# A change to a kernel

A Trainium2 kernel in raw Bass. Each change is traced through the code before it is run; then its result is given, and at the end why.

## The inputs

From the reference program:

~~~python
D_MODEL = 1024
BATCH = 1
SEQ = 256
DEPTH = 1
D_MIX = D_MODEL
POOL_WIDTH = D_MIX // 4
POOL_WINDOWS = (2, 4, 8, 16)
N_POOL_GROUPS = len(POOL_WINDOWS)
POOL_GROUP_DIM = POOL_WIDTH // N_POOL_GROUPS
SSD_WIDTH = D_MIX - POOL_WIDTH
SSD_HEAD_DIM = 64
SSD_HEADS = SSD_WIDTH // SSD_HEAD_DIM
SSD_GROUPS = 4
SSD_HEADS_PER_GROUP = SSD_HEADS // SSD_GROUPS
SSD_STATE = 128
SSD_CONV = 4
SSD_CHUNK = 128
SSD_CONV_DIM = SSD_WIDTH + 2 * SSD_GROUPS * SSD_STATE
IN_PROJ_DIM = POOL_WIDTH + SSD_WIDTH + SSD_CONV_DIM + SSD_HEADS
N_EXPERT_GROUPS = 4
EXPERTS_PER_GROUP = 8
N_EXPERTS = N_EXPERT_GROUPS * EXPERTS_PER_GROUP
TOP_K = 2
EXPERT_FF = 512
MOE_BLOCK = 128
NORM_EPS = 1e-6
MEM_LEN = 256
MLA_NOPE = 128
MLA_ROPE = 64
MLA_V = 128
MLA_HEADS = D_MODEL // MLA_V
MLA_KV_RANK = 256
GLA_HEADS = 4
GLA_DK = D_MODEL // 2 // GLA_HEADS
GLA_DV = D_MODEL // GLA_HEADS
GLA_GATE_RANK = 16
GLA_GATE_NORMALIZER = 16.0
GLA_CHUNK = 64
MEM_HEADS = 4
MEM_DQK = 64
N_BRANCHES = 3
def setup_inputs(seed=0):
    out = dict(first_inputs(seed))
    for name, value in second_inputs(seed + 1).items():
        if name != "x":
            out[name + "_2"] = value
    return out
def setup_inputs(seed=0):
    import zlib
    import numpy as np
    out = dict(_drawn_inputs(seed))
    spreads = {}
    factors = {'conv_b': 2.973,
     'b_group': 8.0,
     'b_router': 3.723,
     'g_mix_2': 3.92,
     'b_gate_2': 27.073,
     'g_ckv_2': 32.594,
     'g_q_nope_2': 35.291,
     'g_k_nope_2': 38.649,
     'g_q_rope_2': 53.38,
     'g_k_rope_2': 47.509,
     'b_gla_gate_2': 25.459,
     'g_gla_out_2': 72.471,
     'g_mem_2': 28.91,
     'g_q_mem_2': 28.091,
     'g_k_mem_2': 22.442,
     'g_ffn_2': 12.485}
    for name, (base, spread) in spreads.items():
        noise = np.random.default_rng([zlib.crc32(name.encode()), seed]).standard_normal(out[name].shape)
        drawn = base * np.exp(spread * noise) if base else spread * noise
        out[name] = __import__('jax').numpy.asarray(drawn.astype(out[name].dtype))
    for name, factor in factors.items():
        out[name] = (out[name] * factor).astype(out[name].dtype)
    return out
~~~

## The kernel

This version passes the check below. Parts that the changes do not touch are left out, as marked.

~~~python
from contextlib import ExitStack
import numpy as np
import concourse.bass as bass
from concourse import mybir
ALU = mybir.AluOpType
ACT = mybir.ActivationFunctionType
AX = mybir.AxisListType
F32 = mybir.dt.float32
F32R = mybir.dt.float32r
I32 = mybir.dt.int32
U32 = mybir.dt.uint32
P = 128
D = 1024
T = 256
TT = T // P
KD = D // P
EPS = 1e-6
POOL_W, SSD_W, HEADS, HD, GROUPS, STATE, CONV = 256, 768, 12, 64, 4, 128, 4
# ... lines 19 to 26 left out
MH, NOPE, ROPE, VD, KVR = 8, 128, 64, 128, 256
GH, DK, DV, GRANK = 4, 128, 256, 16
EH, EQ, EV = 4, 64, 256
# ... lines 30 to 34 left out
BIG = -1e30
ROWS = {}
# ... lines 37 to 53 left out
def constants():
# ... lines 55 to 64 left out
    causal = np.where(f <= p, 0.0, BIG)
# ... lines 66 to 100 left out
class PsumBanks:
# ... lines 102 to 106 left out
    def fill(self, pe, name, reader):
        n = len(self.order)
        if n >= 8:
            r, k = self.order[n - 8]
            pe.wait_ge(self.drained[r], k + 1)
        assert name not in self.by, name
        self.by[name] = (n % 8, reader, self.count[reader])
        self.order.append((reader, self.count[reader]))
        self.count[reader] += 1
        return self.banks[n % 8]
    def full(self, name, ins):
        ins.then_inc(self.filled[self.by[name][1]], 1)
    def wait_drained(self, pe, name):
        _, r, k = self.by[name]
        pe.wait_ge(self.drained[r], k + 1)
    def wait_filled(self, eng, name):
        _, r, k = self.by[name]
        eng.wait_ge(self.filled[r], k + 1)
    def read(self, eng, name, reader):
        b, r, k = self.by[name]
        assert r == reader and k == self.seen[reader], (name, r, k, self.seen[reader])
        eng.wait_ge(self.filled[r], k + 1)
        return self.banks[b]
    def release(self, name, ins, eng):
        _, r, k = self.by[name]
        self.seen[r] += 1
        ins.then_inc(self.drained[r], 1)
        eng.wait_ge(self.drained[r], k + 1)
class WeightRing:
    def __init__(self, ps, slots, landed):
        self.ps, self.slots, self.landed = ps, slots, landed
# ... lines 138 to 160 left out
def build(nc, a, out):
    ctx = ExitStack()
    with ctx:
        def sb(name, cols, dt=F32, parts=P):
# ... lines 165 to 172 left out
        def v3(ap, n):
            return ap.rearrange("p (a b) -> p a b", a=n)
        def over(ap, n, axis):
            x = ap.unsqueeze(axis)
            shape = list(x.shape)
            shape[axis] = n
            return x.to_broadcast(shape)
# ... lines 180 to 185 left out
        hT_sb, hT_r = twin("hT", KD * T)
# ... lines 187 to 189 left out
        fnw = sb("final_norm_rows", D)
# ... lines 191 to 194 left out
        small = sb("small", 1100)
        small_at = [0]
        def tiny(n, dt=F32):
            v = small[:, small_at[0]:small_at[0] + n]
            small_at[0] += n
            assert small_at[0] <= 1100, small_at
            return v if dt == F32 else v.bitcast(dt)
# ... lines 202 to 217 left out
        xn = v3(xn_f, TT)
# ... lines 219 to 258 left out
        acc = v3(acc_f, TT)
# ... lines 260 to 264 left out
        ysum, obr = v3(m2(TT * D), TT), v3(m2(TT * D), TT)
# ... lines 266 to 292 left out
        gates0 = v3(b2(TT * D), TT)
        kv = v3(b2(TT * MH * (NOPE + VD)), TT)
        qnT, qrT = v3(b2(MH * T), MH), v3(b2(4 * T), 4)
        knT, krT = v3(b2(MH * T), MH), b2(T)
        qsqs = [flat(qnT)[:, 0:QW], flat(knT)[:, 0:QW]]
        ksqs = [pr_f[:, 0:MH * NOPE], pT_f]
        ckT = v3(b2(2 * T), 2)
        ropeb = v3(b2(TT * MH * ROPE), TT)
        kr2 = v3(b2(TT * 2 * ROPE), TT)
        nsq = b2(MH * ROPE)
# ... lines 303 to 305 left out
        relu = [fnw[:, n * 2 * T:(n + 1) * 2 * T] for n in range(2)]
        hH, hL = (v3(v_, KD) for v_ in (vm_r[:, :], hT_r[:, :]))
        S = {}
        def ev(name):
            if name not in S:
                S[name] = sem(name)
            return S[name]
        ps = PsumBanks(banks, {r: ev(f"bank_filled_for_{r}") for r in ("dve", "act")},
                       {r: ev(f"bank_drained_by_{r}") for r in ("dve", "act")})
        ps2 = PsumBanks(banks, {r: ev(f"late_bank_filled_for_{r}") for r in ("dve", "act")},
                        {r: ev(f"late_bank_drained_by_{r}") for r in ("dve", "act")})
# ... lines 317 to 319 left out
        high_slots = [ring_mem_r[:, i * 4096:(i + 1) * 4096] for i in (4, 5)]
        ring2 = WeightRing(ps2, slots[:4], [ev(f"late_weights_landed_{i}") for i in range(4)])
        xw_landed = [ev(f"expert_weights_landed_{i}") for i in range(6)]
# ... lines 323 to 329 stand in the diff
        dtr, dta, dtv = (v3(tiny(TT * HEADS), TT) for _ in range(3))
        nega = tiny(HEADS)
        acs = v3(tiny(3 * HEADS), 3)
        eacs, dte = tiny(HEADS), tiny(HEADS)
        gss = tiny(TT * GROUPS)
        rb = tiny(EG + NE)
        lg = v3(tiny(TT * (EG + NE)), TT)
        gm, pg, gsm = tiny(TT), tiny(TT), tiny(TT)
        ohg = v3(tiny(TT * EG), TT)
        gtm = v3(tiny(TT * EG), TT)
        w8, oh1, oh2, t8 = (v3(tiny(TT * EPG), TT) for _ in range(4))
        v1, v2, e2, gate1, gate2 = (tiny(TT) for _ in range(5))
        route_area = area(acc_f[:, 0:D])
        wide = route_area(TT * NE)
        sel1, sel2, sel = (v3(route_area(TT * NE), TT) for _ in range(3))
# ... lines 345 to 347 left out
        dest = [tiny(TT) for _ in range(2)]
        be, slot_col = tiny(1), tiny(1)
        meta = tiny(P + 3, I32)
        in_last = tiny(1)
        npf, wrap = tiny(1), tiny(TT)
# ... lines 353 to 359 stand in the diff
        w_ada, w_in, w_out = a["w_ada"][0], a["w_in"][0], a["w_out"][0]
        w13, w2 = a["w13"][0], a["w2"][0]
        w_in2, w_ukv, w_mkv = a["w_in_2"][0], a["w_ukv_2"][0], a["w_mem_kv_2"][0]
        w_o2, w_up, w_down = a["w_o_2"][0], a["w_up_2"][0], a["w_down_2"][0]
        def cols_of(n, k=KD):
# ... lines 365 to 384 left out
        def _(pe):
            mm = nc.tensor.matmul
            def transposes(ps, name, reader, pieces):
                bank = ps.fill(pe, name, reader)
# ... lines 389 to 392 left out
            def all_channels(ps, name, src):
                for j in range(4):
# ... lines 395 to 404 stand in the diff
            def channels_out(ps, name, reader, lhs, w, col):
# ... lines 406 to 411 stand in the diff
            pe.wait_ge(ev("constants_loaded"), 16)
            pe.wait_ge(ev("param_rows_loaded"), 192)
            transposes(ps, "params", "dve", [(prm_rows[0:NROWS, 0:P], 0), (prm_rows[0:48, P:2 * P], NROWS)])
            def ada(n):
# ... lines 416 to 418 left out
                bank = ps.fill(pe, f"ada{n}", "act")
                for k in range(KD):
# ... lines 421 to 425 left out
            def ada_spread(n):
                ps.wait_drained(pe, f"ada{n}")
                bank = ps.fill(pe, f"adaT{n}", "dve")
# ... lines 429 to 437 left out
                if n:
                    ada_spread(n - 1)
# ... lines 440 to 447 stand in the diff
                channels_out(ps, f"xb{2 * (s_ - 2)}", "act", hT, w, 0)
                if s_ < 5:
                    channels_out(ps, f"xb{2 * (s_ - 2) + 1}", "act", hT, w, 256)
                    ring.last_use(f"xb{2 * (s_ - 2) + 1}")
                else:
                    bank = ps.fill(pe, "dt", "dve")
                    for t in range(TT):
                        for j in range(KD):
                            last = mm(bank[:, t * HEADS:(t + 1) * HEADS], hT[:, j, t * P:t * P + P],
                                      w[:, j, 256:256 + HEADS], start=(j == 0), stop=(j == KD - 1))
# ... lines 458 to 463 left out
            bank = ps.fill(pe, "z0", "act")
            for t in range(TT):
                for j in range(KD):
                    last = mm(bank[:, t * 256:t * 256 + 256], hT[:, j, t * P:t * P + P], w[:, j, 256:512],
                              start=(j == 0), stop=(j == KD - 1))
# ... lines 469 to 471 left out
            bank = ps.fill(pe, "acs", "dve")
# ... lines 473 to 501 left out
            def beside(step):
                for what, n, *t in BESIDE[step]:
# ... lines 504 to 507 left out
                    else:
                        t, part, width, col = (n, 0, 256, 0) if what == "mk" else (
# ... lines 510 to 537 left out
            for n in range(TT * GROUPS):
# ... lines 539 to 543 left out
                bank = ps.fill(pe, f"yd{n}", "dve")
# ... lines 545 to 549 left out
                if t:
                    bank = ps.fill(pe, f"yo{g}", "dve")
# ... lines 552 to 559 left out
            for n in range(2):
                w = cols_of(512)(ring.take(pe))
                tokens_out(ps, f"mix{n}", "dve", mixT, w, 512)
# ... lines 563 to 570 stand in the diff
            bank = ps.fill(pe, "rank", "dve")
            mm(bank[:, 0:NE], C["strict"], sel[:, 0, :], start=True, stop=True)
            mm(bank[:, NE:2 * NE], ones, sel[:, 0, :], start=True, stop=False)
# ... lines 574 to 578 left out
            bank = ps.fill(pe, "experts", "dve")
# ... lines 580 to 585 left out
            def gather(i):
                pe.wait_ge(ev("slots_picked"), i + 1)
                for k in range(KD):
                    dst = (gA, gB)[k // 4][:, (k % 4) * P:(k % 4) * P + P]
                    for t in range(TT):
                        last = mm(dst, xn[:, t, k * P:k * P + P], pick[:, t, :], start=(t == 0), stop=(t == TT - 1))
# ... lines 592 to 667 left out
            for b in range(2):
                for t in range(TT):
                    last = nc.tensor.transpose(tA[:, b * T + t * P:b * T + t * P + P],
                                               mk[:, t * EH * EQ + b * P:t * EH * EQ + b * P + P], ident)
# ... lines 672 to 674 left out
            def softmax_products(name, qs, ks, causal):
                bank = ps2.fill(pe, f"s_{name}", "dve")
                for t in range(TT):
                    at, w = ((0, P), (P, T))[t] if causal else (t * T, T)
# ... lines 679 to 682 left out
            def pieces(causal):
                return ((0, 0), (1, 0), (1, 1)) if causal else ((0, 0), (0, 1), (1, 0), (1, 1))
            def softmax_transposes(name, idx, causal):
                pe.wait_ge(ev("probs_ready"), idx + 1)
                transposes(ps2, f"pT_{name}", "act", [(pr[idx % 3][:, n * P:n * P + P], n * P)
# ... lines 688 to 707 stand in the diff
                ring2.last_use(f"gate{br}{n}t1")
            pe.wait_ge(ev("mem_keys_out"), 1)
# ... lines 710 to 717 stand in the diff
            for n in range(2):
                gate(2, n)
            pe.wait_ge(ev("mem_q_normed"), 1)
# ... lines 721 to 730 left out
            attention(EH, lambda h: ([qmT[64 * (h % 2):64 * (h % 2) + 64, h // 2, :]],
                                     [kmT[64 * (h % 2):64 * (h % 2) + 64, h // 2, :]]), 0,
                      lambda h: lambda k: vm[:, k, h * EV:h * EV + EV], EV, False,
                      [lambda nm=nm, b=b: gla_channels(nm, b) for nm in ("gq", "gk") for b in range(2)])
            w = cols_of(GRANK)(ring2.take(pe))
            bank = ps2.fill(pe, "ga", "act")
            for j in range(KD):
                last = mm(bank[0:GRANK, 0:T], w[:, j, :], hT[:, j, :], start=(j == 0), stop=(j == KD - 1))
# ... lines 739 to 751 left out
            def fill(lvl):
                for nm, n, t in FILLS[lvl]:
                    width = 320 if nm == "ckv" else 512
                    if t == 0:
                        taken[0] = cols_of(width)(ring2.take(pe))
                    bank = ps2.fill(pe, f"{nm}{n}t{t}", "act")
                    for j in range(KD):
                        last = mm(bank[:, 0:width], hT[:, j, t * P:t * P + P], taken[0][:, j, :], start=(j == 0),
                                  stop=(j == KD - 1))
                    ps2.full(f"{nm}{n}t{t}", last)
                    if t:
                        ring2.last_use(f"{nm}{n}t1")
# ... lines 764 to 828 left out
            def mla_args(h):
                lo = 64 * (h % 2)
                return ([qnT[:, h, :], qrT[lo:lo + 64, h // 2, :]], [knT[:, h, :], krT[lo:lo + 64, :]])
# ... lines 832 to 839 stand in the diff
                ring2.last_use(f"wo{n}t1")
            pe.wait_ge(ev("x_normed"), 4)
# ... lines 842 to 849 stand in the diff
                pe.wait_ge(ev("low_parts"), n + 1)
                return cols_of(width, k)(high_slots[n % 2]), cols_of(width, k)(low)
            for n in range(8):
                wH, wL = parts(n, KD, 512)
                for b in range(2):
# ... lines 855 to 860 stand in the diff
                                          start=(j == 0 and m == 0), stop=(j == KD - 1 and m == 2))
                    ps2.full(f"up{n}{b}", last)
                ring2.last_use(f"up{n}1")
            accs = [ps2.fill(pe, f"down{t}{n}", "dve") for t in range(TT) for n in range(2)]
            for g in range(8):
                wH, wL = parts(8 + g, 4, D)
# ... lines 867 to 879 left out
        def _(act):
            do = Chained(act, ev("act_step"))
            A = nc.scalar.activation
            def raise_(name):
                act.sem_inc(ev(name), 1)
            def drain(ps, name, pairs, scale=None, shift=None):
                bank = ps.read(act, name, "act")
                for n, (dst, src) in enumerate(pairs(bank)):
                    sc, sh = (scale[n] if scale else 1.0), (shift[n] if shift else 0.0)
                    ins = A(dst, src, ACT.Identity, bias=sh, scale=sc)
                    if n == len(pairs(bank)) - 1:
                        ps.release(name, ins, act)
                    else:
                        do(ins)
            def to_channels(ps, name, dst, scale, shift):
                for j in (1, 3):
                    drain(ps, f"{name}{j}", lambda bank: [(dst[:, 2 * j + b, :], bank[:, b * T:b * T + T]) for b in range(2)],
# ... lines 897 to 905 left out
            def ada_row(n):
                drain(ps, f"ada{n}", lambda bank: [(mrow[n % 2], bank[:, :])])
# ... lines 908 to 917 left out
            for n in range(4):
                for j in (2 * n, 2 * n + 1):
                    if j < 7:
                        drain(ps, f"xb{j}", lambda bank: [(raw[:, 2 * j:2 * j + 2, 3:3 + T], v3(bank[:, :], 2))])
# ... lines 922 to 931 left out
            drain(ps, "u", lambda bank: [(uT[:, :, PAD:PAD + T], v3(bank[:, :], 2))])
            drain(ps, "z0", lambda bank: [(z[:, :, 0:256], v3(bank[:, :], 2))], [0.5])
# ... lines 934 to 944 left out
            for t in range(TT):
                drain(ps, f"z1t{t}", lambda bank: [(z[:, t, 256:768], bank[:, :])], [0.5])
            act.wait_ge(ev("conv_gated"), 4)
            for t in range(TT):
                if t:
                    segment_exps(1)
                for lo, hi in (((0, 4), (4, 8), (8, 10)) if t == 0 else ((0, 4), (4, 6))):
                    drain(ps, f"xs{t}_{lo}", lambda bank: [(xtok[:, t, lo * P:hi * P], bank[:, 0:(hi - lo) * P])])
# ... lines 953 to 955 left out
            drain(ps, "pool", lambda bank: [(mixT[:, b, :], bank[:, b * T:b * T + T]) for b in range(2)],
                  [prm[:, ROWS["pool_scale"] + b:ROWS["pool_scale"] + b + 1] for b in range(2)])
            for step in BESIDE:
                for what, n, *t in step:
                    if what == "ada":
                        ada_row(n)
                    elif what == "mv":
                        lo, w = ((0, 256), (256, 512), (768, 256))[n]
                        drain(ps, f"mv{n}{t[0]}", lambda bank: [(vm[:, t[0], lo:lo + w], bank[:, 0:w])])
            for j in range(3):
                drain(ps, f"yT{j}", lambda bank: [(mixT[:, 2 + 2 * j + b, :], bank[:, b * T:b * T + T]) for b in range(2)],
                      [prm[:, ROWS["ssd_norm_w"] + 2 * j + b:ROWS["ssd_norm_w"] + 2 * j + b + 1] for b in range(2)])
            for t in range(TT):
                act.wait_ge(ev("x_updated"), 0 + t + 1)
# ... lines 970 to 991 left out
            def hidden_out(i):
                act.wait_ge(ev("hidden_filled"), i * 2 + 1)
                A(hs[:, 0:512], hA[:, :], ACT.Identity).then_inc(ev("hidden_out_by_act"), 1)
            def gate_tanh(i):
                act.wait_ge(ev("hidden_transposed"), i * 2 + 1)
                A(ge, tA[:, :], ACT.Tanh, scale=0.5).then_inc(ev("gate_tanhs"), 1)
            def rows_out(m):
                act.wait_ge(ev("rows_filled_for_act"), m + 1)
                act.wait_ge(ev("parts_filled"), m * 4 + 1)
                A(osb[:, 0:512], oA[:, :], ACT.Identity).then_inc(ev("rows_out_by_act"), 1)
            def turn(i, lc, first):
                hidden_out(i)
                if not first:
# ... lines 1005 to 1007 left out
                if first:
                    act.wait_ge(ev("lead_filled"), 2)
                    lc(A(gate_rows, oB[:, :], ACT.Identity))
# ... lines 1011 to 1020 left out
            A(flat(kmT), tA[:, :], ACT.Identity).then_inc(ev("mem_keys_out"), 1)
            for t in range(TT):
                act.wait_ge(ev("x_updated"), 2 + t + 1)
                do(A(hT_sb[:, 0:D], x[:, t, :], ACT.Square, accum_out=ss[:, t:t + 1]))
# ... lines 1025 to 1031 stand in the diff
            do(A(flat(sinv), flat(ang), ACT.Sin))
            do(A(flat(cosv), flat(rn), ACT.Sin))
            raise_("rope_tables")
            def gate_tanhs(name, buf, cols=None):
                act.wait_ge(ev(f"gate_logits_{name}"), 1)
                for t in range(TT):
                    v_ = buf[:, t, :] if cols is None else buf[:, t, cols]
                    do(A(v_, v_, ACT.Tanh, scale=0.5))
# ... lines 1040 to 1050 stand in the diff
                        n = first + h
                        act.wait_ge(ev("scores_maxed"), n + 1)
                        for t in range(TT):
                            at, w = ((0, P), (P, T))[t] if causal else (t * T, T)
                            v_ = pr[n % 3][:, at:at + w]
# ... lines 1056 to 1064 stand in the diff
            for n in range(2):
                for t in range(TT):
                    drain(ps2, f"gv{n}t{t}", lambda bank: [(gv[:, t, n * 512:n * 512 + 512], bank[:, :])])
            act.wait_ge(ev("log_arg"), 1)
            do(A(flat(lt), flat(lt), ACT.Exp, scale=-1.0))
            do(A(flat(lt), flat(lt), ACT.Ln, bias=1.0))
            raise_("log_done")
            def fill_drains(lvl):
                for nm, n, t in FILLS[lvl]:
                    if nm == "gr":
                        drain(ps2, f"gr{n}t{t}", lambda bank: [(gr[:, t, n * 512:n * 512 + 512], bank[:, :])], [0.5])
                    elif nm == "q":
                        drain(ps2, f"q{n}t{t}", lambda bank: [(q[t][:, n * 512:n * 512 + 512], bank[:, :])])
                    else:
                        drain(ps2, f"ckv0t{t}", lambda bank: [(ckv[t][:, 0, :], bank[:, 0:KVR + ROPE])])
            act.wait_ge(ev("gate_2_added"), 1)
            fill_drains(0)
            for j in range(2):
                drain(ps2, f"cum{j}", lambda bank: [(flat(gbT)[:, j * 512:j * 512 + 512], bank[:, :])])
            for lvl in range(1, LEVELS + 2):
                act.wait_ge(ev("level_differences"), lvl)
                do(A(flat(lev), flat(lev), ACT.Exp))
# ... lines 1087 to 1089 left out
            for t, e_ in enumerate((flat(la), flat(lt))):
                do(A(e_, gr[:, t, :], ACT.Tanh))
            raise_("r_tanh")
            drain(ps2, "cross", lambda bank: [(flat(att[2]), bank[:, :])])
            act.wait_ge(ev("gla_summed"), 1)
            for t, sq_ in enumerate((gqT, gkT)):
                do(A(flat(sq_), obr[:, t, :], ACT.Square))
# ... lines 1097 to 1099 left out
            for t in range(TT):
                do(A(qsqs[t], q[t], ACT.Square))
            raise_("q_squares")
            drain(ps2, "ckT", lambda bank: [(ckT[:, b, :], bank[:, b * T:b * T + T]) for b in range(2)],
                  [prm[:, ROWS["g_ckv"] + b:ROWS["g_ckv"] + b + 1] for b in range(2)])
            for n in range(4):
                for t in range(TT):
                    drain(ps2, f"kv{n}t{t}", lambda bank: [(kv[:, t, n * 512:n * 512 + 512], bank[:, :])])
            for t in range(TT):
                do(A(v3(ksqs[t], MH), v3(kv[:, t, :], MH)[:, :, 0:NOPE], ACT.Square))
            raise_("k_squares")
            gate_tanhs("0a", gates0, slice(0, 512))
            drain(ps2, "krT", lambda bank: [(krT, bank[:, 0:T])])
            for j in range(4):
                drain(ps2, f"qnT{j}", lambda bank: [(flat(qnT)[:, j * 512:j * 512 + 512], bank[:, :])],
                      [prm[:, ROWS["g_q_nope"]:ROWS["g_q_nope"] + 1]])
            for j in range(2):
                drain(ps2, f"qrT{j}", lambda bank: [(flat(qrT)[:, j * 512:j * 512 + 512], bank[:, :])])
# ... lines 1118 to 1125 stand in the diff
                act.wait_ge(ring2.landed[k % 4], 16 * (k // 4 + 1))
                if n >= 2:
                    ring2.wait_used(act, k - 2)
                do(A(high_slots[n % 2], slots[k % 4], ACT.Identity))
# ... lines 1130 to 1132 left out
            for t in range(TT):
                act.wait_ge(ev("x_updated"), 6 + t + 1)
                do(A(flat(ysum)[:, 0:D], x[:, t, :], ACT.Square, accum_out=ss[:, t:t + 1]))
            raise_("squares")
            for j in range(4):
                ps2.wait_filled(act, f"h4{j}")
                bank = ps2.banks[ps2.by[f"h4{j}"][0]]
                for b in range(2):
                    c = 2 * j + b
                    do(A(hH[:, c, :], bank[:, b * T:b * T + T], ACT.Identity,
                         scale=prm[:, ROWS["g_ffn"] + c:ROWS["g_ffn"] + c + 1]))
                raise_("ffn_input_high")
            for n in range(8):
                for b in range(2):
# ... lines 1147 to 1149 left out
                    bank = ps2.read(act, f"up{n}{b}", "act")
                    ps2.release(f"up{n}{b}", A(relu[b], bank[:, :], ACT.Relu), act)
                    do(A(flat(aH[n])[:, b * 512:b * 512 + 512], relu[b], ACT.Square))
# ... lines 1153 to 1157 left out
        def _(dve):
# ... lines 1159 to 1161 left out
            def raise_(name):
                dve.sem_inc(ev(name), 1)
            def ts(out_, in_, s1, op0, s2=None, op1=ALU.bypass):
                return V.tensor_scalar(out_, in_, s1, s2, op0, op1)
            def tt(out_, x_, y_, op):
                return V.tensor_tensor(out_, x_, y_, op)
            def stt(out_, x_, s_, y_, op0, op1):
                return V.scalar_tensor_tensor(out_, x_, s_, y_, op0, op1)
            def rsqrt(dst, n, sums_, width):
                v, w = rt[0][:, 0:n], rt[1][:, 0:n]
                at = 0
                for m, wd in (width if isinstance(width, list) else [(n, width)]):
                    do(ts(v[:, at:at + m], sums_[:, at:at + m], 1.0 / wd, ALU.mult, EPS, ALU.add))
                    at += m
                do(ts(w.bitcast(I32), v.bitcast(I32), 1, ALU.logical_shift_right))
                do(ts(dst.bitcast(I32), w.bitcast(I32), -1.0, ALU.mult, 1597463007.0, ALU.add))
                for _ in range(3):
                    do(tt(w, dst, dst, ALU.mult))
                    do(stt(w, w, -0.5, v, ALU.mult, ALU.mult))
                    do(stt(dst, w, 1.5, dst, ALU.add, ALU.mult))
            def times_sigmoid(dst, tanh_half, y_):
                do(stt(dst, tanh_half, 1.0, y_, ALU.add, ALU.mult))
            def to_channels(ps, name, dst, scale, shift):
                for j in (0, 2):
                    bank = ps.read(dve, f"{name}{j}", "dve")
                    for b in range(2):
                        c = 2 * j + b
                        o_, i_ = dst[:, c, :], bank[:, b * T:b * T + T]
# ... lines 1190 to 1199 left out
            norm_no = [0]
            def normalize(dst, src):
                norm_no[0] += 1
                dve.wait_ge(ev("squares"), norm_no[0])
                rsqrt(rs[:, 0:TT], TT, ss, D)
                for t in range(TT):
                    do(ts(dst[:, t, :], src[:, t, :], rs[:, t:t + 1], ALU.mult))
# ... lines 1207 to 1299 left out
            def heads(v, n=HD):
# ... lines 1301 to 1353 left out
            def add_gated(ps, names, gate_rows, buf):
                for n in range(2):
                    for t in range(TT):
                        bank = ps.read(dve, f"{names}{n}t{t}", "dve")
                        cols = slice(n * 512, n * 512 + 512)
# ... lines 1359 to 1475 left out
            def gate(i, lc):
# ... lines 1477 to 1479 left out
                stt(sT, gt, 0.5, tB[:, :], ALU.mult, ALU.mult).then_inc(ev("hidden_gated"), 1)
# ... lines 1481 to 1509 left out
            def turn(i, lc, first):
# ... lines 1511 to 1517 left out
                if not first:
                    add_parts(i - 1, 0)
                slots_in(i + 1, lc)
                if first:
# ... lines 1522 to 1539 left out
            dve.wait_ge(ev("parts_added"), pairs * 4 + 1)
            for t in range(TT):
                do(tt(acc[:, t, :], acc[:, t, :], g2b[:, :], ALU.mult))
# ... lines 1543 to 1557 stand in the diff
            ROUND = float(1.5 * 2 ** 23)
            do(ts(rn, ang, float(1.0 / (2 * np.pi)), ALU.mult, ROUND, ALU.add))
            do(ts(rn, rn, -ROUND, ALU.add))
# ... lines 1561 to 1563 left out
            for c_ in (c1, c2, c3):
                do(stt(ang, rn, -c_, ang, ALU.mult, ALU.add))
            PI_ = 3.1415925
            do(ts(rn, ang, float(np.pi / 2), ALU.add))
            do(ts(sinv, rn, float(np.pi), ALU.is_gt))
            do(stt(rn, sinv, -float(2 * np.pi), rn, ALU.mult, ALU.add))
            do(ts(rn, rn, -PI_, ALU.max, PI_, ALU.min))
            do(ts(ang, ang, -PI_, ALU.max, PI_, ALU.min))
            raise_("angles_ready")
            dve.wait_ge(ev("rope_tables"), 1)
            for t in range(TT):
                bank = ps2.read(dve, f"mqt{t}", "dve")
                ps2.release(f"mqt{t}", V.tensor_copy(qm[:, t, :], bank[:, 0:256]), dve)
            head_norm(heads(flat(qm), EQ), TT * EH, EQ, G_QM, heads(flat(qsq), EQ))
            raise_("mem_q_normed")
            def gate_logits(br, name, buf, rows, halves=(0, 1)):
                dve.wait_ge(ev(f"gate_bias_loaded_{br}"), 16)
                for n in halves:
                    for t in range(TT):
                        cols = slice(n * 512, n * 512 + 512)
# ... lines 1584 to 1599 stand in the diff
                        if n >= 3:
                            ps2.wait_filled(dve, f"pT_{n - 3}")
                        if causal:
                            ps2.release(f"s_{n}", tt(pr[n % 3][:, 0:3 * P], bank[:, 0:3 * P], C["causal"], ALU.add), dve)
                            do(V.tensor_reduce(mxs[n % 3][:, 0:1], pr[n % 3][:, 0:P], AX.X, ALU.max))
                            do(V.tensor_reduce(mxs[n % 3][:, 1:2], pr[n % 3][:, P:3 * P], AX.X, ALU.max))
                        else:
                            ps2.release(f"s_{n}", V.tensor_copy(pr[n % 3], bank[:, :]), dve)
# ... lines 1608 to 1621 stand in the diff
            dve.wait_ge(ev("gla_rows_loaded"), 48)
            for t in range(TT):
                bank = ps2.read(dve, f"lg{t}", "dve")
                ps2.release(f"lg{t}", tt(la[:, t, :], bank[:, :], bgla, ALU.add), dve)
            do(stt(flat(lt), flat(la), -1.0, flat(la), ALU.mult, ALU.max))
            raise_("log_arg")
            do(ts(flat(la), flat(la), 0.0, ALU.min))
            dve.wait_ge(ev("log_done"), 1)
            do(tt(flat(la), flat(la), flat(lt), ALU.subtract))
            do(ts(flat(la), flat(la), 1.0 / 16.0, ALU.mult))
            raise_("log_decays")
            for t in range(TT):
                bank = ps2.read(dve, f"lvl0{t}", "dve")
                ps2.release(f"lvl0{t}", tt(att[t], v3(bank[:, :], GH), over(ident, GH, 1), ALU.mult), dve)
# ... lines 1636 to 1691 left out
            def rotate(dst, src, t, n):
# ... lines 1693 to 1700 left out
                do(tt(dst[:, :, NI:ROPE], dst[:, :, NI:ROPE], tmp, ALU.add))
            for t in range(TT):
                head_norm(ckv[t][:, :, KVR:KVR + ROPE], 1, ROPE, G_KR, nsq[:, 0:ROPE].unsqueeze(1))
                rotate(kr2[:, t:t + 1, 0:ROPE], ckv[t][:, :, KVR:KVR + ROPE], t, 1)
                do(V.tensor_copy(kr2[:, t, ROPE:2 * ROPE], kr2[:, t, 0:ROPE]))
            raise_("rope_k_ready")
            gate_logits(0, "0a", gates0, fnw, (0,))
            dve.wait_ge(ev("q_squares"), 1)
            for part, (lo, w) in enumerate(((0, NOPE), (NOPE, ROPE))):
                for t in range(TT):
                    at = (part * TT + t) * MH
                    do(V.tensor_reduce(hss[:, at:at + MH], v3(qsqs[t], MH)[:, :, lo:lo + w], AX.X, ALU.add))
            rsqrt(rs[:, 0:2 * TT * MH], 2 * TT * MH, hss, [(TT * MH, NOPE), (TT * MH, ROPE)])
            for t in range(TT):
                qh = v3(q[t], MH)
                do(tt(qh[:, :, 0:NOPE], qh[:, :, 0:NOPE], over(rs[:, t * MH:(t + 1) * MH], NOPE, 2), ALU.mult))
                do(tt(qh[:, :, NOPE:], qh[:, :, NOPE:], over(rs[:, (TT + t) * MH:(TT + t + 1) * MH], ROPE, 2), ALU.mult))
                do(tt(qh[:, :, NOPE:], qh[:, :, NOPE:], over(G_QR, MH, 1), ALU.mult))
                rotate(heads(ropeb[:, t, :], ROPE), qh[:, :, NOPE:], t, MH)
            raise_("mla_q_ready")
            dve.wait_ge(ev("k_squares"), 1)
            for t in range(TT):
                do(V.tensor_reduce(hss[:, t * MH:(t + 1) * MH], v3(ksqs[t], MH), AX.X, ALU.add))
            rsqrt(rs[:, 0:TT * MH], TT * MH, hss, NOPE)
            for t in range(TT):
                kh = v3(kv[:, t, :], MH)[:, :, 0:NOPE]
# ... lines 1727 to 1736 stand in the diff
                dve.wait_ge(ev("high_parts"), n + 1)
                at = (FFN_LOAD + n) % 4
                do(tt(low_slots[at], slots[at], high_slots[n % 2].bitcast(F32), ALU.subtract))
# ... lines 1740 to 1742 left out
            for n in range(2):
                for t in range(TT):
                    bank = ps2.read(dve, f"wo{n}t{t}", "dve")
                    dst = x[:, t, n * 512:n * 512 + 512]
                    ps2.release(f"wo{n}t{t}", tt(dst, bank[:, :], dst, ALU.add), dve)
                    if n:
                        raise_("x_updated")
            normalize(xn, x)
            raise_("x_normed")
            for j in range(4):
                bank = ps2.read(dve, f"h4{j}", "dve")
                dve.wait_ge(ev("ffn_input_high"), j + 1)
                for b in range(2):
                    c = 2 * j + b
                    ins = stt(hL[:, c, :], bank[:, b * T:b * T + T], prm[:, ROWS["g_ffn"] + c:ROWS["g_ffn"] + c + 1],
                              hH[:, c, :].bitcast(F32), ALU.mult, ALU.subtract)
                    if b:
                        ps2.release(f"h4{j}", ins, dve)
# ... lines 1761 to 1779 left out
        def _(pool):
# ... lines 1781 to 1811 left out
            pool.wait_ge(ev("x_updated"), 2)
            rows_of(g1b[:, :], a["b_gate_2"][0][2 * D:3 * D], "gate_bias_loaded_2")
            pool.wait_ge(ev("x_updated"), 4)
            rows_of(g2b[:, :], a["b_gate_2"][0][D:2 * D], "gate_bias_loaded_1")
            pool.wait_ge(ev("x_updated"), 6)
# ... lines 1817 to 1821 left out
        def _(sp):
# ... lines 1823 to 1955 left out
~~~

## The check

Each version is built for the chip and then run in the instruction-level simulator with its race detector on. The run must end, and the outputs must be finite and agree with the reference within bounds. A version can fail by a data race, a semaphore race, a deadlock, NaN or inf, wrong values, a read of memory that it has not written, or a refusal by the build. The simulator fills memory that was never written with NaN and refuses most reads of bytes that still belong to an earlier tile.

## Change 1, to the kernel above

~~~diff
--- before.py
+++ after.py
@@ -323,7 +323,7 @@
         cs = tiny(KD)
         ctmp = tiny(KD)
         modc = tiny(48)
-        ss = tiny(2)
+        ss, ss_w = tiny(TT), tiny(TT)
         rs = tiny(40)
         rt = [tiny(40) for _ in range(2)]
         dt_b, alog_b, dskip_b = tiny(HEADS), tiny(HEADS), tiny(HEADS)
@@ -353,7 +353,7 @@
         pos_i, pos_f = tiny(TT, I32), tiny(TT)
         NI = ROPE // 2
         ang, rn, cosv, sinv = (v3(tiny(TT * NI), TT) for _ in range(4))
-        mxs, sums = [tiny(TT) for _ in range(3)], [tiny(TT) for _ in range(3)]
+        mxs, sums, inverse = ([tiny(TT) for _ in range(m)] for m in (3, 3, 4))
         hss = tiny(40)
         def k_rows(w, cols):
             return w.rearrange("(k p) n -> p k n", p=P)[:, :, cols]
@@ -395,10 +395,18 @@
                     transposes(ps, f"{name}{j}", ("dve", "act")[j % 2],
                                [(src[:, t, (2 * j + b) * P:(2 * j + b + 1) * P], b * T + t * P)
                                 for b in range(2) for t in range(TT)])
+            fresh = [None]
+            def input_block(j):
+                if fresh[0] and j % 2 == 0:
+                    banks_, name = fresh[0]
+                    banks_.wait_drained(pe, f"{name}{j // 2}")
+                    if j == KD - 2:
+                        fresh[0] = None
             def tokens_out(ps, name, reader, lhs, w, width, col=0, k=KD):
                 for t in range(TT):
                     bank = ps.fill(pe, f"{name}t{t}", reader)
                     for j in range(k):
+                        input_block(j)
                         last = mm(bank[:, 0:width], lhs[:, j, t * P:t * P + P], w[:, j, col:col + width],
                                   start=(j == 0), stop=(j == k - 1))
                     ps.full(f"{name}t{t}", last)
@@ -406,6 +414,7 @@
                 bank = ps.fill(pe, name, reader)
                 for b in range(2):
                     for j in range(KD):
+                        input_block(j)
                         last = mm(bank[:, b * T:b * T + T], w[:, j, col + b * P:col + b * P + P], lhs[:, j, :],
                                   start=(j == 0), stop=(j == KD - 1))
                 ps.full(name, last)
@@ -440,8 +449,7 @@
             ada_spread(ADA1[-1])
             pe.wait_ge(ev("x_normed"), 1)
             all_channels(ps, "h1", xn)
-            for j in range(4):
-                ps.wait_drained(pe, f"h1{j}")
+            fresh[0] = (ps, "h1")
             for s_ in range(2, 6):
                 wd = IN_SLOTS[s_][1]
                 w = cols_of(wd)(ring.take(pe))
@@ -563,8 +571,7 @@
                 ring.last_use(f"mix{n}t1")
             pe.wait_ge(ev("x_normed"), 2)
             all_channels(ps, "h2", xn)
-            for j in range(4):
-                ps.wait_drained(pe, f"h2{j}")
+            fresh[0] = (ps, "h2")
             pe.wait_ge(ev("router_loaded"), 32)
             tokens_out(ps, "router", "dve", hT, wr, EG + NE)
             pe.wait_ge(ev("chosen"), 1)
@@ -688,20 +695,21 @@
                                                      for n in range(len(pieces(causal)))])
             def softmax_values(name, idx, value, width, causal):
                 ps2.wait_drained(pe, f"pT_{name}")
-                bank = ps2.fill(pe, f"o_{name}", "dve")
+                bank = ps2.fill(pe, f"o_{name}", "act")
                 for n, (t, k) in enumerate(pieces(causal)):
                     last = mm(bank[:, t * width:t * width + width], pT[idx % 2][:, n * P:n * P + P], value(k),
                               start=(k == 0), stop=(k == 1 or (causal and t == 0)))
                 ps2.full(f"o_{name}", last)
             def attention(heads, args, first, value, width, causal, fill=()):
-                for h in range(heads + 2):
+                for h in range(heads + 3):
                     if h < heads:
                         softmax_products(f"{first + h}", *args(h), causal)
                     if h < len(fill):
                         fill[h]()
-                    if h >= 2:
+                    if 2 <= h < heads + 2:
                         softmax_transposes(f"{first + h - 2}", first + h - 2, causal)
-                        softmax_values(f"{first + h - 2}", first + h - 2, value(h - 2), width, causal)
+                    if h >= 3:
+                        softmax_values(f"{first + h - 3}", first + h - 3, value(h - 3), width, causal)
             def gate(br, n):
                 w = cols_of(512)(ring2.take(pe))
                 tokens_out(ps2, f"gate{br}{n}", "dve", hT, w, 512)
@@ -710,8 +718,7 @@
             pe.wait_ge(ev("parts_added"), pairs * 4 + 1)
             pe.wait_ge(ev("x_normed"), 3)
             all_channels(ps2, "h3", xn)
-            for j in range(4):
-                ps2.wait_drained(pe, f"h3{j}")
+            fresh[0] = (ps2, "h3")
             w = cols_of(256)(ring2.take(pe))
             tokens_out(ps2, "mq", "dve", hT, w, 256)
             ring2.last_use("mqt1")
@@ -832,8 +839,7 @@
             attention(MH, mla_args, EH, lambda h: lambda k: kv[:, k, h * 256 + P:h * 256 + 256], VD, True)
             pe.wait_ge(ev("branches_summed"), 1)
             all_channels(ps2, "ysT", ysum)
-            for j in range(4):
-                ps2.wait_drained(pe, f"ysT{j}")
+            fresh[0] = (ps2, "ysT")
             for n in range(2):
                 w = cols_of(512)(ring2.take(pe))
                 tokens_out(ps2, f"wo{n}", "dve", hT, w, 512)
@@ -842,8 +848,7 @@
             for j in range(4):
                 transposes(ps2, f"h4{j}", "dve", [(xn[:, t, (2 * j + b) * P:(2 * j + b + 1) * P], b * T + t * P)
                                                  for b in range(2) for t in range(TT)])
-            for j in range(4):
-                ps2.wait_drained(pe, f"h4{j}")
+            fresh[0] = (ps2, "h4")
             def parts(n, k, width):
                 ring2.take(pe)
                 low = low_slots[(FFN_LOAD + n) % 4]
@@ -855,6 +860,7 @@
                     bank = ps2.fill(pe, f"up{n}{b}", "act")
                     for c in range(2):
                         for j in range(KD):
+                            input_block(j)
                             at = (2 * b + c) * P
                             for m, (w_, h_) in enumerate(((wH, hH), (wH, hL), (wL, hH))):
                                 last = mm(bank[:, c * T:c * T + T], w_[:, j, at:at + P], h_[:, j, :],
@@ -1025,7 +1031,7 @@
             raise_("squares")
             for t in range(TT):
                 act.wait_ge(ev("x_updated"), 4 + t + 1)
-                do(A(hT_sb[:, 0:D], x[:, t, :], ACT.Square, accum_out=ss[:, t:t + 1]))
+                do(A(hT_sb[:, 0:D], acc[:, t, :], ACT.Square, accum_out=ss_w[:, t:t + 1]))
             raise_("squares")
             to_channels(ps2, "h3", hT, prm[:, ROWS["g_mix"]:ROWS["g_mix"] + 8], None)
             act.wait_ge(ev("angles_ready"), 1)
@@ -1040,11 +1046,11 @@
                 raise_(f"gate_tanhs_{name}")
             gate_tanhs("2", gates2)
             drain(ps2, "mqT", lambda bank: [(flat(qmT), bank[:, :])])
-            def attention(heads, first, scale, causal, fill=()):
-                for h in range(heads + 2):
+            def attention(heads, first, scale, causal, width, fill=()):
+                for h in range(heads + 3):
                     if h < len(fill):
                         fill[h]()
-                    if h >= 2:
+                    if 2 <= h < heads + 2:
                         w = 3 * P if causal else 4 * P
                         drain(ps2, f"pT_{first + h - 2}", lambda bank: [(pT[(first + h - 2) % 2][:, 0:w], bank[:, 0:w])])
                     if h < heads:
@@ -1056,9 +1062,15 @@
                             do(A(v_, v_, ACT.Exp, bias=mxs[n % 3][:, t:t + 1], scale=scale,
                                  accum_out=sums[n % 3][:, t:t + 1]))
                         raise_("probs_ready")
+                    if h >= 3:
+                        n = first + h - 3
+                        act.wait_ge(ev("sums_inverted"), n + 1)
+                        drain(ps2, f"o_{n}", lambda bank: [(obr[:, t, (h - 3) * width:(h - 2) * width],
+                                                            bank[:, t * width:(t + 1) * width]) for t in range(TT)],
+                              [inverse[n % 4][:, t:t + 1] for t in range(TT)])
             def gla_channels(nm, dst, b, scale):
                 drain(ps2, f"{nm}{b}", lambda bank: [(flat(dst)[:, b * 512:b * 512 + 512], bank[:, :])], [scale])
-            attention(EH, 0, EQ ** -0.5, False,
+            attention(EH, 0, EQ ** -0.5, False, EV,
                       [lambda nm=nm, dst=dst, b=b, s_=s_: gla_channels(nm, dst, b, s_)
                        for nm, dst, s_ in (("gq", gqT, DK ** -0.5), ("gk", gkT, 1.0)) for b in range(2)])
             drain(ps2, "ga", lambda bank: [(gaT[0:GRANK, :], bank[0:GRANK, 0:T])])
@@ -1118,8 +1130,8 @@
             for j in range(4):
                 drain(ps2, f"knT{j}", lambda bank: [(flat(knT)[:, j * 512:j * 512 + 512], bank[:, :])],
                       [prm[:, ROWS["g_k_nope"]:ROWS["g_k_nope"] + 1]])
-            attention(MH, EH, (NOPE + ROPE) ** -0.5, True)
             gate_tanhs("0b", gates0, slice(512, 1024))
+            attention(MH, EH, (NOPE + ROPE) ** -0.5, True, VD)
             to_channels(ps2, "ysT", hT, 0.5, None)
             def high_part(n):
                 k = FFN_LOAD + n
@@ -1543,15 +1555,23 @@
                 do(tt(x[:, t, :], x[:, t, :], acc[:, t, :], ALU.add))
                 raise_("x_updated")
             dve.wait_ge(ev("final_rows_loaded"), 16)
-            norm_no[0] += 1
+            for t in range(TT):
+                do(tt(acc[:, t, :], x[:, t, :], fnw[:, :], ALU.mult))
+                raise_("x_updated")
+            norm_no[0] += 2
             dve.wait_ge(ev("squares"), norm_no[0])
-            rsqrt(rs[:, 0:TT], TT, ss, D)
-            for t in range(TT):
-                do(stt(x[:, t, :], x[:, t, :], rs[:, t:t + 1], fnw[:, :], ALU.mult, ALU.mult))
-                raise_("x_updated")
-            normalize(xn, x)
+            rs1, rs2 = rs[:, 0:TT], rs[:, TT:2 * TT]
+            rsqrt(rs1, TT, ss, D)
+            do(tt(rs2, rs1, rs1, ALU.mult))
+            do(tt(ss_w, ss_w, rs2, ALU.mult))
+            rsqrt(rs2, TT, ss_w, D)
+            do(tt(rs2, rs2, rs1, ALU.mult))
+            for t in range(TT):
+                do(ts(xn[:, t, :], acc[:, t, :], rs2[:, t:t + 1], ALU.mult))
             raise_("x_normed")
             to_channels(ps2, "h3", hT, prm[:, ROWS["g_mix"]:ROWS["g_mix"] + 8], None)
+            for t in range(TT):
+                do(ts(x[:, t, :], acc[:, t, :], rs1[:, t:t + 1], ALU.mult))
             dve.wait_ge(ev("positions_loaded"), 16)
             do(V.tensor_copy(pos_f, pos_i))
             do(tt(ang, over(C["inv"], TT, 1), over(pos_f, NI, 2), ALU.mult))
@@ -1584,16 +1604,16 @@
                         bank = ps2.read(dve, f"gate{br}{n}t{t}", "dve")
                         ps2.release(f"gate{br}{n}t{t}", tt(buf[:, t, cols], bank[:, :], rows[:, cols], ALU.add), dve)
                 raise_(f"gate_logits_{name}")
-            def add_gated_branch(buf, first=False):
+            def add_gated_branch(buf, first=False, cols=slice(0, D)):
                 for t in range(TT):
                     if first:
-                        times_sigmoid(ysum[:, t, :], buf[:, t, :], obr[:, t, :])
+                        times_sigmoid(ysum[:, t, cols], buf[:, t, cols], obr[:, t, cols])
                     else:
-                        times_sigmoid(buf[:, t, :], buf[:, t, :], obr[:, t, :])
-                        do(tt(ysum[:, t, :], ysum[:, t, :], buf[:, t, :], ALU.add))
+                        times_sigmoid(buf[:, t, cols], buf[:, t, cols], obr[:, t, cols])
+                        do(tt(ysum[:, t, cols], ysum[:, t, cols], buf[:, t, cols], ALU.add))
             gate_logits(2, "2", gates2, g1b)
-            def attention(n_heads, first, scale, causal, width):
-                for h in range(n_heads + 2):
+            def attention(n_heads, first, scale, causal, then=None):
+                for h in range(n_heads + 1):
                     if h < n_heads:
                         n = first + h
                         bank = ps2.read(dve, f"s_{n}", "dve")
@@ -1608,14 +1628,15 @@
                             do(V.tensor_reduce(mxs[n % 3], v3(pr[n % 3], TT), AX.X, ALU.max))
                         do(ts(mxs[n % 3], mxs[n % 3], -scale, ALU.mult))
                         raise_("scores_maxed")
-                    if h >= 2:
-                        n = first + h - 2
-                        bank = ps2.read(dve, f"o_{n}", "dve")
-                        do(V.reciprocal(rs[:, 0:TT], sums[n % 3]))
-                        dst = obr[:, :, (h - 2) * width:(h - 1) * width]
-                        ps2.release(f"o_{n}", tt(dst, v3(bank[:, 0:TT * width], TT), over(rs[:, 0:TT], width, 2),
-                                                 ALU.mult), dve)
-            attention(EH, 0, EQ ** -0.5, False, EV)
+                    if 1 <= h <= n_heads:
+                        n = first + h - 1
+                        dve.wait_ge(ev("probs_ready"), n + 1)
+                        do(V.reciprocal(inverse[n % 4], sums[n % 3]))
+                        raise_("sums_inverted")
+                    if then and h == n_heads - 1:
+                        then()
+            attention(EH, 0, EQ ** -0.5, False)
+            ps2.wait_drained(dve, f"o_{EH - 1}")
             dve.wait_ge(ev("gate_tanhs_2"), 1)
             add_gated_branch(gates2, True)
             raise_("gate_2_added")
@@ -1727,10 +1748,14 @@
                 do(tt(kh, kh, over(rs[:, t * MH:(t + 1) * MH], NOPE, 2), ALU.mult))
             raise_("mla_k_ready")
             gate_logits(0, "0b", gates0, fnw, (1,))
-            attention(MH, EH, (NOPE + ROPE) ** -0.5, True, VD)
-            for name in ("0a", "0b"):
-                dve.wait_ge(ev(f"gate_tanhs_{name}"), 1)
-            add_gated_branch(gates0)
+            def first_heads_done():
+                ps2.wait_drained(dve, f"o_{EH + MH // 2 - 1}")
+                dve.wait_ge(ev("gate_tanhs_0a"), 1)
+                add_gated_branch(gates0, cols=slice(0, D // 2))
+            attention(MH, EH, (NOPE + ROPE) ** -0.5, True, first_heads_done)
+            ps2.wait_drained(dve, f"o_{EH + MH - 1}")
+            dve.wait_ge(ev("gate_tanhs_0b"), 1)
+            add_gated_branch(gates0, cols=slice(D // 2, D))
             raise_("branches_summed")
             to_channels(ps2, "ysT", hT, 0.5, None)
             def low_part(n):
~~~

### Trace

**1. The hunks.**
- `small`: `ss_w` (2 columns) and four `inverse` vectors (8 columns) are added.
- PE: `fresh` and `input_block` replace block waits after h1, h2, h3, ysT and h4. They gate `hT`, and `hH`/`hL`.
- PE attention: the reader of `o_` becomes "act", and values lag transposes by one trip (heads+3 trips).
- ACT: the second Square reads `acc` into `ss_w`. ACT drains `o_` into `obr`, scaled by `inverse`. `gate_tanhs("0b")` moves before the MLA attention.
- DVE: the two norms are fused through `acc`, with `rs1` and `rs2`. New semaphore `sums_inverted`. `add_gated_branch` takes columns, and half of it runs inside the attention.

**2. Space in `small`.** Growth is 10 columns against `assert small_at[0] <= 1100`. The printed `tiny` calls sum to about 1041 after the change. Some lines are left out, so the total cannot be formed; the growth is small.

**3. `input_block`.** Does a matmul read an `hT` block before it is drained?
- Bank `h1j` holds channels 2j and 2j+1. At j=0 the wait is for h10, at 2 h11, at 4 h12, at 6 h13, and then `fresh` is cleared.
- Each wait precedes the `mm` that reads `lhs[:, j]`. The first product goes through all eight j (b=0 or t=0), so later trips follow all four waits in PE program order.
- h2 meets router, h3 meets mq and ysT meets wo0, all with k=8. For h4, `up` calls `input_block(j)` before all three products. The h4 drain is DVE's second `stt`, which follows `ffn_input_high`, so `hH` is covered as well.
- No removed wait guarded anything else printed before the first reader. The reads are ordered by `banks_.wait_drained(pe, f"{name}{j // 2}")`.

**4. Reader order for "act".** `read` asserts that fills and reads agree.
- PE trip h fills s_h (dve), fill[h], pT_{h-2}, then o_{h-3}. ACT trip h reads fill[h], pT_{h-2}, then o_{h-3}.
- EH=4: at h=3 both sides do gk1, pT_1, o_0. At h=6 both do o_3 only, then `ga`.
- MH=8: h=10 does o_11 alone. The orders agree and DVE no longer reads `o_`.

**5. Deadlock in attention?**
- First trips: DVE h=0 raises `scores_maxed` 1. ACT exp0 raises `probs_ready` 1. DVE h=1 handles s1 and then inverts 0. PE h=2 transposes pT_0. ACT h=3 drains pT_1, does exp3, and waits `sums_inverted` 1, raised at DVE h=1.
- Middle, MLA without fills: s_h recycles pT_{h-5}'s bank, drained at ACT trip h-3. pT_{h-2} recycles o_{h-6}, drained at trip h-3. o_{h-3} recycles s_{h-2}, released at DVE trip h-2. All lie behind.
- DVE h=7 raises `scores_maxed` 12 and inverts n=10, then `first_heads_done` waits for o_7. ACT drains o_7 at its trip 6, needing `sums_inverted` 8 (DVE trip 4) and scores through n=10 (DVE trip 6). ACT trip 7 needs scores n=11, raised before `then()`.
- Last: DVE h=8 inverts n=11, then waits for o_11. No cycle appears.

**6. Reused attention buffers.**
- `pT[idx % 2]`: does the pT_2 drain overwrite pT[0] while o_0 reads it? ACT has already drained o_0 at trip 3, waiting for its filled count, before it drains pT_2 at trip 4.
- `sums[n % 3]`: exp3 rewrites sums[0]. It waits `scores_maxed` 4, raised at DVE h=3 after the h=1 reciprocal.
- `inverse[n % 4]`: writing n=4 reuses the entry o_0 read. DVE waits `probs_ready` 5, raised by ACT after its o_0 drain. In general o_{n-4} is drained on ACT trip n-1-first, before exp n.
- `pr` and `mxs` keep `ps2.wait_filled(dve, f"pT_{n - 3}")`, and PE's transpose follows the exp.

**7. ACT writing `obr`.** Could it overtake an old reader of `obr`? DVE was the former writer at this place. ACT's first write waits `sums_inverted`, which DVE raises after its earlier work. In MLA, value 5 comes after DVE's preceding program, though the GLA branch add itself is on left-out lines.
- Readers: DVE waits o_3 before adding gates2, o_7 before columns 0:512 and o_11 before 512:1024. Heads 0 to 3 at VD=128 fill exactly 512 columns, so ACT's heads 4 to 7 are disjoint from the early read.
- The operands are legal: fp32 PSUM in, SBUF out, and a `[P, 1]` scale. The Trainium skill's ScalarE page lists per-partition pointers for scale.

**8. `gate_tanhs("0b")` earlier.** Does ACT block something DVE needs? DVE raises `gate_logits_0b` before its MLA attention, and ACT comes here after draining knT. The PE lines that issue that gate are left out, but DVE reads the gate bank before any MLA `s_` bank and DVE fills are in order, so it precedes attention. It writes columns 512:1024 of `gates0`, disjoint from the early half.

**9. Fused norm arithmetic.** acc = x·w and r1 = rsqrt(mean x²+eps). `ss_w` becomes ss_w·r1², so r2 includes eps correctly, and xn = acc·r1·r2, x = acc·r1. `rs1` is rs[:, 0:2] and `rs2` is rs[:, 2:4]; `rsqrt` works in `rt` and leaves rs1 alone. The algebra agrees.

**10. Norm semaphores.** `x_updated` is 3, 4 after the addition and 5, 6 after the product; ACT waits 2+t+1 and 4+t+1. `squares` reaches 5, with norm_no going from 3 to 5. The later normalize waits 6. DVE overwrites x only after waiting for 5, hence after ACT has read it.
- Pool is released at `x_updated` 6. If the load there is into `fnw`, its last use as the norm weight is the product, already done.

**11. `acc` kept alive longer.** It is now read until x = acc·rs1. Could a DMA reuse those bytes after `x_updated` 4 or 6? Printed Pool loads go to `g1b` and `g2b`; lines 1817 to 1821 and SP's lines are left out. No printed writer touches `acc`. DVE's next writes follow its own reads, and ACT's rope work waits for `angles_ready`, raised later.

**12. Weighing.** No fault follows from the printed lines. The riskiest new access is ACT's `inverse[n % 4]` read with the `obr` write, closed by `act.wait_ge(ev("sums_inverted"), n + 1)` and by DVE's `probs_ready` wait for reuse. The remaining doubt is unseen aliasing of `acc` and the capacity of `small`. The forecast is a pass.

Verdict before the run: it passes the check (chance of passing: 80 in 100).

### Result

The version passed the check.

## Why change 1 passed

A near version failed with a data race:

~~~text
RaceCondition: Single-core race (core 0)
READ(small) without proper synchronization with prior op WRITE(small) which is DVE instruction #757, but this READ is only synchronized with DVE instructions through #755.
Prior Instruction I-5424 : DVE Reciprocal wait:S[probs_ready]>=4 out=[dt.float32@small_set+993:[[1100, 128], [1, 2]]] in=[dt.float32@small_set+987:[[1100, 128], [1, 2]]]  update:S[dve_step]++1
[cut]
~~~

From that version to this one (the hunks that bear on the fault; 8 others are left out):

~~~diff
--- before.py
+++ after.py
@@ -354,5 +354,5 @@
         NI = ROPE // 2
         ang, rn, cosv, sinv = (v3(tiny(TT * NI), TT) for _ in range(4))
-        mxs, sums, inverse = ([tiny(TT) for _ in range(3)] for _ in range(3))
+        mxs, sums, inverse = ([tiny(TT) for _ in range(m)] for m in (3, 3, 4))
         hss = tiny(40)
         def k_rows(w, cols):
@@ -1063,5 +1068,5 @@
                         drain(ps2, f"o_{n}", lambda bank: [(obr[:, t, (h - 3) * width:(h - 2) * width],
                                                             bank[:, t * width:(t + 1) * width]) for t in range(TT)],
-                              [inverse[n % 3][:, t:t + 1] for t in range(TT)])
+                              [inverse[n % 4][:, t:t + 1] for t in range(TT)])
             def gla_channels(nm, dst, b, scale):
                 drain(ps2, f"{nm}{b}", lambda bank: [(flat(dst)[:, b * 512:b * 512 + 512], bank[:, :])], [scale])
@@ -1627,5 +1632,5 @@
                         n = first + h - 1
                         dve.wait_ge(ev("probs_ready"), n + 1)
-                        do(V.reciprocal(inverse[n % 3], sums[n % 3]))
+                        do(V.reciprocal(inverse[n % 4], sums[n % 3]))
                         raise_("sums_inverted")
                     if then and h == n_heads - 1:
~~~

The weak place is the reuse of `inverse`. In one ACT trip the exponentials of head h raise `probs_ready` before the drain of `o_{h-3}` reads its scale. DVE's `dve.wait_ge(ev("probs_ready"), n + 1)` therefore proves only that drains of earlier ACT trips are done.

With `inverse[n % 3]`, the reciprocal of head 3 overwrites the entry of head 0 once `probs_ready` is 4. ACT raises that count in trip 3, just before `o_0` reads the entry. The message fits: `DVE Reciprocal wait:S[probs_ready]>=4`, output at 993, input at 987. Those are `inverse[0]` and `sums[0]`, since the printed `tiny` calls sum to 987 and 993 there. The reader is cut; it is likely ACT's drain of `o_0`. Its latest DVE ordering is `scores_maxed` 4, ahead of the reciprocals of heads 2 and 3, which fits "through #755" against #757.

With `inverse[n % 4]`, entry 0 is next written for head 4, after `probs_ready` 5. Head 4 is the first head of the MLA attention (`EH` is 4), so ACT raises that count only in trip 0 of its second `attention` call, and `release` has by then waited for the `o_0` drain. Inside the MLA attention the margin is one trip: `o_4` is drained in trip 3, and head 8 raises `probs_ready` 9 in trip 4. The rule comes from the code's order, and the message confirms it. The `input_block` lines also differ but touch no `small` bytes.

The trace in hindsight. The forecast was right. Step 6 decided it: "o_{n-4} is drained on ACT trip n-1-first, before exp n" is exactly the margin that three entries lack and four have. Step 2's 1041 recounts exactly from the printed `tiny` calls, and the message's offset 993 agrees with that count up to `inverse`. The bank recycling in step 5, the `x_updated` counts in step 10 and the `o_` order in step 4 also recount. Steps 7, 8 and 11 leaned in part on left-out lines (the GLA branch add, the PE issue of gate 0b, other writers of `acc`). The pass settles the doubts on the capacity of `small` and on `acc` aliasing for the simulator; chip behaviour was not run.

To carry over. When a per-head scalar passes to another engine through a small ring, check whether the semaphore that frees an entry is raised before or after that engine's last read of it within the same trip, and count ring entries from that.
